# A change to a kernel

A Trainium2 kernel in raw Bass. Each change is traced through the code before it is run; then its result is given, and at the end why.

## The inputs

From the reference program:

~~~python
D_MODEL = 1024
BATCH = 1
SEQ = 256
DEPTH = 2
GRID_W = 64
CTX_LEN = 256
N_MIXERS = 2
N_HEADS = 16
HEAD_DIM = D_MODEL // N_HEADS
NA_KH = 8
NA_KW = 16
NA_QCB = NA_KW
NA_KCB = 2 * NA_KW
WA_KV_HEADS = 4
WA_GROUPS = N_HEADS // WA_KV_HEADS
WA_WINDOW = 128
WA_BLOCK = 128
D_FF = 2816
FFN_RES = 0.5
ROPE_BASE = 10000.0
N_MOD = 9
ALPHA = (2 * DEPTH) ** 0.25
BETA = (8 * DEPTH) ** -0.25
LN_EPS = 1e-5
NEG_INF = -1e30
N_NA_LAYERS = (DEPTH + 1) // 2
N_WA_LAYERS = DEPTH // 2
EPS = 1e-6
FFN_DIM = 1408
Q_BLOCK = 128
SB_HEADS = 4
SB_HEAD_DIM = 64
SB_WIDTH = SB_HEADS * SB_HEAD_DIM
ML_HEADS = 4
ML_HEAD_DIM = 128
ML_WIDTH = ML_HEADS * ML_HEAD_DIM
ML_CHUNK = 128
ML_CONV = 4
ML_FORGET_BIAS_LO = 3.0
ML_FORGET_BIAS_HI = 6.0
MLA_HEADS = 4
MLA_NOPE = 64
MLA_ROPE = 32
MLA_QK = MLA_NOPE + MLA_ROPE
MLA_V = 64
MLA_WIDTH = MLA_HEADS * MLA_V
MLA_Q_RANK = 256
MLA_KV_RANK = 128
ROPE_THETA = 10000.0
N_BRANCH = 3
N_IN = sum(w for _, w in SEGMENTS)
_drawn_inputs = setup_inputs
def setup_inputs(seed=0):
    out = dict(first_inputs(seed))
    for name, value in second_inputs(seed + 1).items():
        if name != "x":
            out[name + "_2"] = value
    return out
def setup_inputs(seed=0):
    import zlib
    import numpy as np
    out = dict(_drawn_inputs(seed))
    spreads = {}
    factors = {'b_mod': 4.81,
     'na_rpb': 8.0,
     'wa_sinks': 8.0,
     'ffn1_norm_2': 4.368,
     'mix_norm_2': 3.165,
     'ml_conv_b_2': 50.69,
     'ml_out_norm_2': 7.252,
     'mla_q_norm_2': 8.0,
     'mla_kv_norm_2': 8.0,
     'mla_q_gain_2': 8.0,
     'mla_k_gain_2': 8.0,
     'ffn2_norm_2': 5.486}
    for name, (base, spread) in spreads.items():
        noise = np.random.default_rng([zlib.crc32(name.encode()), seed]).standard_normal(out[name].shape)
        drawn = base * np.exp(spread * noise) if base else spread * noise
        out[name] = __import__('jax').numpy.asarray(drawn.astype(out[name].dtype))
    for name, factor in factors.items():
        out[name] = (out[name] * factor).astype(out[name].dtype)
    return out
~~~

## The kernel

This version passes the check below. Parts that the changes do not touch are left out, as marked.

~~~python
from contextlib import ExitStack
import numpy as np
import concourse.bass as bass
from concourse import mybir
P = 128
D = 1024
KC = D // P
S = 256
T2 = 2 * S
FF = 2816
HALF = FF // 2
FC = HALF // P
FF2 = 1408
NH = 16
HD = 64
GRID_W = 64
# ... lines 17 to 20 left out
N_MOD = 9
MOD_CHUNKS = 2 * N_MOD * KC
START_CHUNKS = 2 * KC
# ... lines 24 to 26 left out
QK = 96
# ... lines 28 to 37 left out
        self.sem, self.name, self.book, self.n = sem, name, book, 0
    def up(self, label=None):
        self.n += 1
        if label is not None:
            self.book[(self.name, label)] = self.n
        return self.sem, 1
    def here(self):
        return self.sem, self.n
    def at(self, *label):
        label = label[0] if len(label) == 1 else label
        if (self.name, label) not in self.book:
            self.book.setdefault("missing", set()).add((self.name, label))
        return self.sem, self.book.get((self.name, label), 1)
def columns(*widths):
    at, out = 0, {}
# ... lines 53 to 58 left out
CONSTW, N_CONSTW = columns(("rope_cos", S), ("rope_sin", S))
# ... lines 60 to 73 left out
        at, n = cols[name]
# ... lines 75 to 125 left out
        self.array, self.index, self.n, self.kc = array, index, n, kc
        self.size = kc * 256
def plan():
    phases = {}
    def ffn(name, arrays, at, halves):
        for half in range(halves):
# ... lines 132 to 135 left out
    for j, what in enumerate("qkv"):
# ... lines 137 to 152 left out
    for ph in phases.values():
        ph.u0 = u
        u += ph.n
    return phases
def build(nc, A, book):
    phases = plan()
# ... lines 159 to 161 left out
    def sb(name, shape, dt=F32, scope=ctx):
        return scope.enter_context(nc.sbuf_tensor(name, shape, dt))
    def sem(name):
        return ctx.enter_context(nc.semaphore(name))
    def tally(name):
        return Tally(sem(name), name, book)
    banks = ctx.enter_context(nc.psum_tensor("banks", [P, 8, 512], F32))
    raw = [sb(f"raw{i}", [P, FC * 256]) for i in range(2)]
    whi = [sb(f"whi{i}", [P, FC * 256], F32R) for i in range(2)]
    wlo = [sb(f"wlo{i}", [P, FC * 256], F32R) for i in range(2)]
    h = sb("h", [P, KC, T2])
    squares = sb("squares", [P, 2, T2])
    sums = sb("sums", [P, 2, T2])
    scaled = sb("scaled", [P, 2, T2])
    full_u = sb("full_u", [P, 2, T2])
    rstd = sb("rstd", [P, T2])
    var = sums[:, 0]
# ... lines 179 to 193 left out
    gA = sb("gA", [P, 6, KC], scope=block1)
    bA = sb("bA", [P, 6, KC], scope=block1)
    uhi = sb("uhi", [P, KC, T2], F32R, scope=block1)
    ulo = sb("ulo", [P, KC, T2], F32R, scope=block1)
# ... lines 198 to 253 left out
    window_tables = mod_slot[:, 0, 0:N_CONSTW]
    window_mask = squares[:].rearrange("p a b -> p (a b)")
    def c(name):
        table, cols = next((t, n) for t, n in ((k1, CONST1), (window_tables, CONSTW), (k2, CONST2)) if name in n)
        at, n = cols[name]
        return table[:, at:at + n]
    def vec2(l, name, k=0, n=1):
        at = VEC2[name][0] + k
        return v2[:, l, at:at + n]
    ident = c("ident")
    landed = [sem("weights_landed_0"), sem("weights_landed_1")]
    hi_done = sem("weights_hi_done")
# ... lines 266 to 271 stand in the diff
    scale_used = sem("start_scale_weights_used")
    c_cols_loaded = sem("modulation_columns_loaded")
    mod_done = sem("modulation_products_done")
    window_loaded = sem("window_tables_loaded")
    mask_loaded = sem("window_mask_loaded")
    crow_loaded = sem("modulation_inputs_loaded")
    inputs_loaded = sem("inputs_loaded")
    block2_loaded = sem("block2_inputs_loaded")
    mla_loaded = sem("mla_weights_loaded")
    bias_loaded = [[sem(f"na_bias_loaded_{i}_{side}") for side in range(2)] for i in range(2)]
    stored = sem("output_stored")
    f_silu, f_hi, f_split = sem("ffn_silu_done"), sem("ffn_hidden_hi_done"), sem("ffn_hidden_split_done")
    PE_, ACT_, DVE_, POOL_ = tally("pe_step"), tally("act_step"), tally("dve_step"), tally("pool_step")
# ... lines 285 to 295 left out
    after_norm = [ph for name, ph in phases.items() if name.endswith((".in0", ".q", ".z"))]
    split_early = {ph.u0 + 1 for ph in after_norm}
    def split_hi(act, u, it=None, early=False):
        if u >= n_units or (it is None and u in split_early and not early):
            return
        act.wait_ge(landed[u % 2], plus(16 * (u // 2 + 1), 16, it))
        if u >= 2:
            act.wait_ge(product, plus(2 * (u - 1), 4, it))
        act.copy(whi[u % 2][:, 0:unit_size[u]], raw[u % 2][:, 0:unit_size[u]]).then_inc(hi_done, 1)
    def split_lo(dve, u, it=None, early=False):
        if u >= n_units or (it is None and u in split_early and not early):
            return
        n = unit_size[u]
        dve.wait_ge(hi_done, plus(u + 1, 2, it))
        dve.tensor_tensor(wlo[u % 2][:, 0:n], raw[u % 2][:, 0:n], whi[u % 2][:, 0:n].bitcast(F32),
                          ALU.subtract).then_inc(lo_done, 1)
    def sweep(e, ph, one, tail=0):
        first = min(2, ph.n)
# ... lines 314 to 322 left out
    def start_unit(pe, u, it=None, per=2):
        pe.wait_ge(lo_done, plus(u + 1, per, it))
        if u >= 2:
            pe.wait_ge(evicted, plus(u - 1, per, it))
    def bank(u, half):
        return 2 * (u % 2) + half
    def cols(t, u, k, a, b):
        return t[u % 2][:, k * 256 + a:k * 256 + b]
    def feature_major(pe, u, half, chunks, x_hi, x_lo, T, out=None, arrived=None):
        out = banks[:, bank(u, half), 0:T] if out is None else out
        for n, k in enumerate(chunks):
            if arrived is not None:
                pe.wait_ge(*arrived(k))
            w_hi, w_lo = cols(whi, u, k, half * P, half * P + P), cols(wlo, u, k, half * P, half * P + P)
            pe.matmul(out, w_hi, x_hi[:, k, 0:T], start=(n == 0), stop=False)
# ... lines 338 to 343 stand in the diff
        for k in range(KC):
            pe.wait_ge(*DVE_.at("u", s, k))
            for v in (u,):
                for half in range(2):
                    out = banks[:, bank(v, half), 0:T]
                    w_hi, w_lo = (cols(t, v, k, half * P, half * P + P) for t in (whi, wlo))
                    pe.matmul(out, w_hi, x_hi[:, k, 0:T], start=(k == 0), stop=False)
                    pe.matmul(out, w_hi, x_lo[:, k, 0:T], start=False, stop=False)
                    mm = pe.matmul(out, w_lo, x_hi[:, k, 0:T], start=False, stop=(k == KC - 1))
                    if k == KC - 1:
                        mm.then_inc(product, 1)
# ... lines 355 to 361 left out
    MOD_FIRST = {"L0.ffn0.in0": 16, "L0.ffn0.out0": 32, "L0.ffn0.in1": 40, "L0.q": 56, "L0.k": 64, "L0.ffn1.in0": 72,
# ... lines 363 to 368 left out
    def mod_loads(pool, name):
        first = MOD_FIRST[name]
        count = 2 * KC if ".in" in name else KC
        if first == START_CHUNKS:
            for n in range(first, first + 2):
                mod_load(pool, n)
            first, count = first + 2, count - 2
# ... lines 376 to 378 left out
    def mod_products(dve, n, it=None, source=None, ready=None):
        source_of_start = source is not None
        source = mod_slot[:, n % 2] if source is None else source
        ready = (mod_landed[n % 2], plus(16 * ((n - START_CHUNKS) // 2 + 1), 32, it)) if ready is None else ready
# ... lines 383 to 385 left out
        for v in range(2):
            before = 2 * (n if source_of_start else n - KC) + v
# ... lines 388 to 437 left out
        first, last = chunks[0] * KC, (chunks[-1] + 1) * KC
        mv = mods[:].rearrange("p l m v -> p (l m) v")[:, first:last]
        at = VEC1["b_mod"][0]
        bias = v1[:, at + first:at + last].rearrange("p (m o) -> p m o", o=1)
# ... lines 442 to 453 left out
        for what, s in zip(parts[0::2], parts[1::2]):
# ... lines 455 to 477 left out
    VECTORS_AFTER = {
# ... lines 479 to 498 left out
        for half in range(2):
            act.copy(scale_rows()[:, half * T2:(half + 1) * T2], banks[0:2, 4 + half, :])\
                .then_inc(*ACT_.up("scale rows"))
        split_hi(act, 1, early=True)
# ... lines 503 to 505 left out
        for cc in ccs:
# ... lines 507 to 510 left out
    def sums_pool(pool, s, T, source, mean):
        for cc in range(KC - 1):
            if mean:
                pool.wait_ge(*source(cc))
                if cc == 0:
                    pool.tensor_copy(sums[:, 0, 0:T], h[:, 0, 0:T]).then_inc(*POOL_.up(("sum", s, cc)))
                else:
                    pool.wait_ge(*POOL_.at("sum", s, cc - 1))
                    pool.tensor_tensor(sums[:, 0, 0:T], sums[:, 0, 0:T], h[:, cc, 0:T], ALU.add)\
                        .then_inc(*POOL_.up(("sum", s, cc)))
            pool.wait_ge(*ACT_.at("sq", s, cc))
            if cc == 0:
                pool.tensor_copy(sums[:, 1, 0:T], squares[:, 0, 0:T]).then_inc(*POOL_.up(("sq sum", s, cc)))
            else:
                pool.wait_ge(*POOL_.at("sq sum", s, cc - 1))
                pool.tensor_tensor(sums[:, 1, 0:T], sums[:, 1, 0:T], squares[:, cc % 2, 0:T], ALU.add)\
                    .then_inc(*POOL_.up(("sq sum", s, cc)))
    def means_pe(pe, s, T, source):
        def mean_of(bank_, summed, x, ready):
            pe.matmul(banks[:, bank_, 0:T], c("mean1024"), summed, start=True, stop=False)
            pe.wait_ge(*ready)
            return pe.matmul(banks[:, bank_, 0:T], c("mean1024"), x, start=False, stop=True)
        if source is not None:
            pe.wait_ge(*POOL_.at("sum", s, KC - 2))
            mean_of(4, sums[:, 0, 0:T], h[:, KC - 1, 0:T], source(KC - 1)).then_inc(*PE_.up(("mean", s)))
        pe.wait_ge(*POOL_.at("sq sum", s, KC - 2))
        mean_of(5, sums[:, 1, 0:T], squares[:, (KC - 1) % 2, 0:T], ACT_.at("sq", s, KC - 1))\
            .then_inc(*PE_.up(("means", s)))
# ... lines 539 to 558 left out
        dve.tensor_scalar(var[:, 0:T], var[:, 0:T], 0.0, None, ALU.max).then_inc(*DVE_.up(("var", s)))
        for cc in range(CENTRED_EARLY):
# ... lines 561 to 564 left out
    def layer_input_act(act, s, T, ready, scale, shift, x_hi, src=None):
        for cc in range(KC):
# ... lines 567 to 577 left out
            act.activation(full_u[:, cc % 2, 0:S], x[:, 0:S], ACT.Identity, scale=scale(cc, 0),
                           bias=shift(cc, 0)).then_inc(*ACT_.up(("full", s, cc)))
    def full_ctx_pool(pool, s):
        for cc in range(KC):
# ... lines 582 to 599 left out
    def residual_pool(pool, s, T):
        if s < 5:
            full_ctx_pool(pool, s)
            pool.wait_ge(*POOL_.at("full", s, KC - 1))
        for cc in range(KC):
            pool.wait_ge(*ACT_.at("full", s, cc))
            if s == 0:
                pool.tensor_scalar(h[:, cc, 0:T], h[:, cc, 0:T], ALPHA, None, ALU.mult)\
                    .then_inc(*POOL_.up(("h", s, cc)))
            else:
                pool.tensor_scalar(h[:, cc, 0:T], h[:, cc, 0:T], gA[:, s - 1, cc:cc + 1],
# ... lines 611 to 616 stand in the diff
        return lambda cc, kind: vS0[:, s, cc, kind:kind + 1]
    def norm1_dve(dve, s, T):
        if s in TAKES:
            split_lo(dve, TAKES[s].u0 + 1, early=True)
        centre_dve(dve, s, T)
        dve.wait_ge(*ACT_.at("rstd", s))
        for cc in range(KC + 1):
            if cc < KC:
                dve.wait_ge(*DVE_.at("centred", s, cc))
                dve.tensor_tensor(h[:, cc, 0:T], h[:, cc, 0:T], rstd[:, 0:T], ALU.mult)\
                    .then_inc(*DVE_.up(("n", s, cc)))
            if cc < KC - CENTRED_EARLY:
                centre_chunk(dve, s, T, cc + CENTRED_EARLY)
            if cc and s < 6:
                low_dve(dve, s, T, cc - 1, uhi, ulo)
    def norm1_act(act, s, T):
        rstd_act(act, s, T, True)
        if s < 6:
            layer_input_act(act, s, T, lambda cc: DVE_.at("n", s, cc), scale1(s), shift1(s), uhi)
            return
        for cc in range(KC):
            act.wait_ge(*DVE_.at("n", s, cc))
            act.activation(h[:, cc, 0:T], h[:, cc, 0:T], ACT.Identity, scale=vS1[:, s, cc, 0:1],
                           bias=vS0[:, s, cc, 0:1]).then_inc(*ACT_.up(("h", s, cc)))
# ... lines 641 to 653 left out
        at = VEC2[name][0]
# ... lines 655 to 661 left out
        for cc in range(KC + 1):
# ... lines 663 to 678 left out
        for cc in range(KC):
# ... lines 680 to 685 left out
        for cc in range(KC + 1):
# ... lines 687 to 697 left out
    seen, at = {}, 0
    for name, ph in phases.items():
# ... lines 700 to 702 left out
    WIDE = dict(hi=fhi, lo=flo, a=silu_a, full=hidden)
    NARROW = dict(hi=f2hi, lo=f2lo, a=silu_a2, full=hidden2)
    folded_seen, at = {}, 0
# ... lines 706 to 709 left out
        ph = phases[name]
# ... lines 711 to 721 left out
    def folded_in_dve(dve, name, s, buf):
        ph = phases[name]
        def one(u, i, it):
# ... lines 725 to 733 left out
            dve.tensor_tensor(buf["full"][:, u % 2, 0:S], banks[:, bank(u, 1), 0:S], rstd[:, 0:S], ALU.mult)                .then_inc(evicted, 1)
            dve.wait_ge(evicted, plus(u + 1, 2, it))
            dve.wait_ge(f_silu, plus(f + 1, 2, it))
            dve.tensor_tensor(buf["full"][:, u % 2, 0:S], buf["a"][:, u % 2, 0:S], buf["full"][:, u % 2, 0:S],
                              ALU.mult).then_inc(f_full, 1)
            if it is not None or u + 1 < ph.u0 + ph.n:
                split_lo(dve, u + 2, it)
            dve.wait_ge(f_hi, plus(f + 1, 2, it))
            dve.tensor_tensor(buf["lo"][:, i, 0:S], buf["full"][:, u % 2, 0:S],
                              buf["hi"][:, i, 0:S].bitcast(F32), ALU.subtract).then_inc(f_split, 1)
        sweep(dve, ph, one, 2)
# ... lines 745 to 750 stand in the diff
                    means_pe(pe, s, S, None)
                return
            start_unit(pe, u, it)
            for half in range(2):
                feature_major(pe, u, half, range(KC), x_hi, x_lo, T).then_inc(product, 1)
        sweep(pe, ph, one)
    def ffn_in_act(act, name, T, buf):
        ph = phases[name]
# ... lines 759 to 768 left out
    def ffn_in_dve(dve, name, T, buf):
        ph = phases[name]
        def one(u, i, it):
            f = seen[name] + u - ph.u0
            split_lo(dve, u + 1, it)
            dve.wait_ge(product, plus(2 * u + 2, 4, it))
# ... lines 775 to 777 left out
            dve.tensor_tensor(buf["full"][:, u % 2, 0:T], buf["a"][:, u % 2, 0:T], banks[:, bank(u, 1), 0:T],
                              ALU.mult).then_inc(evicted, 1)
            dve.wait_ge(f_hi, plus(f + 1, 2, it))
            dve.tensor_tensor(buf["lo"][:, i, 0:T], buf["full"][:, u % 2, 0:T],
                              buf["hi"][:, i, 0:T].bitcast(F32), ALU.subtract).then_inc(f_split, 1)
            if it is not None and name in MOD_FIRST:
                for n in range(2):
# ... lines 785 to 805 stand in the diff
            split_hi(act, ph.u0 + i + 1)
            if s in FOLDED:
                for cc in (2 * i, 2 * i + 1):
                    act.wait_ge(*last_evicted(ph)(cc))
                    folded_hi_act(act, s, cc)
            if s is None:
                continue
            if i < ph.n - 1:
                squares_act(act, s, T, last_evicted(ph), (2 * i, 2 * i + 1))
                continue
            act.preload_act_table_set("natural_log_exp_and_others")
            squares_act(act, s, T, last_evicted(ph), (KC - 2,))
            if s not in FOLDED:
                split_hi(act, (TAKES[s] if s in TAKES else TAKES[s + 1]).u0 + 1, early=True)
# ... lines 820 to 826 stand in the diff
                for cc in (2 * i - 2, 2 * i - 1):
                    folded_lo_dve(dve, s, cc)
            for half in range(2):
                cc = 2 * i + half
                dve.wait_ge(product, 2 * u + half + 1)
                if ready is not None:
                    dve.wait_ge(*ready(cc))
                for kind, a, b in kinds(T):
                    ins = dve.scalar_tensor_tensor(h[:, cc, a:b], banks[:, bank(u, half), a:b], gated_by(cc, kind),
                                                   h[:, cc, a:b], ALU.mult, ALU.add)
                if half == 0 and i == ph.n - 1:
                    ins.then_inc(*DVE_.up(("half of last unit", ph.u0)))
            ins.then_inc(evicted, 1)
# ... lines 840 to 845 stand in the diff
            split_lo(dve, TAKES[s].u0 + 1, early=True)
    def gate1(s):
        return lambda cc, kind: vG[:, s, cc, kind:kind + 1]
    def block1_ffn(engine, e, tag, s, T):
        after = dict(s=s + 1, T=T)
# ... lines 851 to 872 stand in the diff
        if n >= 2:
            pe.wait_ge(*ACT_.at(tag, "exp", n - 2))
        for side, t in enumerate(steps[n]["tiles"]):
            pe.matmul(banks[:, score_bank(n, side), 0:steps[n]["n"]], t["q"], t["k"], start=True, stop=True)\
                .then_inc(*PE_.up((tag, "scores", n)))
    def attention_pe(pe, tag, steps):
# ... lines 879 to 888 left out
        def values(n):
# ... lines 890 to 893 left out
            last = t["n"] // P - 1
            for j in range(last + 1):
                for side, tile in enumerate(t["tiles"]):
                    p0, a = tile["at"]
# ... lines 898 to 909 left out
    def exps_act(act, tag, steps, n):
        w = steps[n]["n"]
        for side, t in enumerate(steps[n]["tiles"]):
# ... lines 913 to 916 left out
            act.activation(probs(n, side)[:, 0:w], banks[:, score_bank(n, side), 0:w], ACT.Exp, scale=-1.0,
                           bias=small[:, i:i + 1], accum_out=small[:, 4 + i:5 + i])\
# ... lines 919 to 1004 left out
                    tiles[-1]["added ready"] = POOL_.at("bias", hd) if t == 0 else None
                steps.append(step(tiles, group=ck, chunk=ck, first=(t == 0), last=(t == 3), width=T2, most=T2))
        return steps
    def wa_steps():
        steps = []
        for ck in range(KC):
            for t in range(2):
                tiles = []
                for side in range(2):
# ... lines 1014 to 1020 left out
                        v=[vv[:, kt, kv * HD:(kv + 1) * HD] for kt in range(4)], at=(p0, t * P)))
                    tiles[-1]["added ready"] = (mask_loaded, 16)
                steps.append(step(tiles, group=ck, chunk=ck, first=(t == 0), last=(t == 1), width=S, most=T2))
        return steps
    def qkv_pe(pe, tag, s, Tq):
# ... lines 1026 to 1034 stand in the diff
                    feature_major(pe, ph.u0 + i, half, range(KC), uhi, ulo, T).then_inc(product, 1)
                if tag == "L1":
                    at = 2 * (i - 1) if what == "q" else KC - 2
                    wa_rope_pe(pe, (at, at + 1))
        ph = phases[f"{tag}.v"]
# ... lines 1040 to 1050 left out
    def before_v_tile_pe(pe, tag, tile):
# ... lines 1052 to 1063 left out
        if tile == 4:
            pe.wait_ge(evicted, phases["L1.v"].u0)
            scores_pe(pe, tag, wa_steps(), 1)
    def qkv_act(act, tag, Tq):
        for what, T, dst, scale in (("q", Tq, qT, -HD ** -0.5), ("k", T2, kT, 1.0)):
            ph = phases[f"{tag}.{what}"]
            for i in range(ph.n):
                u = ph.u0 + i
                split_hi(act, u + 1)
                for half in range(2):
# ... lines 1074 to 1079 stand in the diff
            split_hi(act, u + 1)
            for half in range(2):
                if tag == "L0" and i == ph.n - 1:
                    exps_act(act, tag, na_steps(), half)
                act.wait_ge(product, 2 * u + half + 1)
                ins = act.copy(vv[:, 2 * half:2 * half + 2, i * 256:(i + 1) * 256],
                               banks[:, bank(u, half), :].rearrange("p (t n) -> p t n", t=2))
            ins.then_inc(evicted, 1)
    def qkv_dve(dve, tag):
        done = 0
        for what in "qkv":
            name = f"{tag}.{what}"
            ph = phases[name]
            for i in range(ph.n):
                split_lo(dve, ph.u0 + i + 1)
# ... lines 1095 to 1100 stand in the diff
            vectors_after(dve, name)
    def qkv_done(e, tag):
        ph = phases[f"{tag}.v"]
        e.wait_ge(evicted, ph.u0 + ph.n)
    def rope_chunk(j):
        return qT[:, j, 0:S] if j < KC else kT[:, j - KC, 0:S]
    def wa_rope_pe(pe, chunks):
        for j in chunks:
            pe.wait_ge(evicted, phases["L1.q"].u0 + j // 2 + 1)
            if j >= 4:
                pe.wait_ge(*DVE_.at("rotated", j - 4))
            pe.matmul(banks[:, 4 + j % 4, 0:S], c("rope_perm"), rope_chunk(j), start=True, stop=True)\
                .then_inc(*PE_.up(("swapped", j)))
    def wa_rope_dve(dve, units_done):
        chunks = {2: (0, 1), 3: (2, 3), 4: (4, 5), 5: (6, 7, 8, 9)}.get(units_done, ())
        for j in chunks:
            x = rope_chunk(j)
            t = sums[:, j % 2, 0:S]
            dve.wait_ge(window_loaded, 16)
# ... lines 1120 to 1123 left out
            dve.tensor_tensor(x, x, t, ALU.add).then_inc(*DVE_.up(("rotated", j)))
    def bias_pool(pool):
# ... lines 1126 to 1133 left out
        for ck in range(KC):
            for side in range(2):
                pool.wait_ge(bias_loaded[ck % 2][side], 16 * (ck // 2 + 1))
                bias = na_bias[ck % 2][:, side, :].rearrange("p (r c) -> p r c", c=GRID_W)
                pool.tensor_tensor(bias, mask, bias, ALU.subtract).then_inc(*POOL_.up(("bias", 2 * ck + side)))
# ... lines 1139 to 1144 left out
    def early(l, k):
# ... lines 1146 to 1150 left out
    LF, CUM, FTOT, R_, M_, RMAX, NEGM, EXPARG, EXPS, DEN, RDEN, SS, MNEW, ABS = 0, 1, 2, 3, 4, 5, 6, 7, 9, 11, 13, 14, 15, 16
# ... lines 1152 to 1209 left out
        act.activation(e, e, ACT.Exp, scale=-1.0).then_inc(*ACT_.up())
        act.wait_ge(*ACT_.here())
        act.activation(e, e, ACT.Ln, bias=c("one")).then_inc(*ACT_.up(("sb ln", l, r)))
# ... lines 1213 to 1315 left out
        act.activation(ab, ab, ACT.Exp, scale=-1.0).then_inc(*ACT_.up())
        act.wait_ge(*ACT_.here())
        act.activation(ab, ab, ACT.Ln, bias=c("one")).then_inc(*ACT_.up(("ml ln", l)))
# ... lines 1319 to 1356 left out
        act.activation(slot(SS), slot(SS), ACT.Ln, scale=1 / 128, bias=c("rms_eps")).then_inc(*ACT_.up())
        act.wait_ge(*ACT_.here())
        act.activation(slot(SS), slot(SS), ACT.Exp, scale=-0.5).then_inc(*ACT_.up(("ml rms", l)))
# ... lines 1360 to 1387 left out
        tt, up = dve.tensor_tensor, DVE_.up
# ... lines 1389 to 1426 left out
        tt, up = dve.tensor_tensor, DVE_.up
# ... lines 1428 to 1539 left out
        act.activation(ckv_rstd, var_, ACT.Exp, scale=-0.5).then_inc(*ACT_.up(("mla rms", l)))
# ... lines 1541 to 1553 left out
        act.activation(q_heads, q, ACT.Copy, scale=vec2(l, "q_gain")[0:QK]).then_inc(*ACT_.up())
# ... lines 1555 to 1559 left out
        act.activation(slot(QSCALE), slot(QSCALE), ACT.Exp, scale=-0.5).then_inc(*ACT_.up(("mla q scale", l)))
# ... lines 1561 to 1681 left out
        ph = phases[f"M{l}.z"]
# ... lines 1683 to 1747 left out
        ph = phases[f"M{l}.z"]
# ... lines 1749 to 1828 left out
        ph = phases[f"M{l}.z"]
# ... lines 1830 to 1897 left out
        ph = phases[f"M{l}.ffn0.out0"]
# ... lines 1899 to 1909 left out
        up, TURN, MAGIC = DVE_.up, 2 * np.pi, float(1.5 * 2 ** 23)
        first = float(np.float32(6.28125))
# ... lines 1912 to 1942 left out
        ph = phases[f"M{l}.merge"]
# ... lines 1944 to 1957 left out
        for half in range(2):
# ... lines 1959 to 1961 left out
        ph = phases[f"M{l}.merge"]
# ... lines 1963 to 1978 left out
        for half in range(2):
# ... lines 1980 to 1983 left out
    def merge_dve(dve, l):
        ph = phases[f"M{l}.merge"]
        for i in range(ph.n):
# ... lines 1987 to 1995 left out
            for half in range(2):
                dve.wait_ge(product, 2 * u + half + 1)
                for b in range(3):
                    src = banks[:, bank(u, half), b * S:(b + 1) * S] if b < 2 else banks[:, 4 + half, 0:S]
                    ins = dve.tensor_tensor(gated[:, half, b, :], gate[:, 2 * b + half, :], src, ALU.mult)
# ... lines 2001 to 2006 left out
        ph = phases[f"M{l}.merge"]
# ... lines 2008 to 2020 left out
    def _(sp):
# ... lines 2022 to 2025 left out
        sp.dma_start(h[:], A["x"]).then_inc(inputs_loaded, 16)
        sp.dma_start(v2[:], A["vec2"]).then_inc(vec2_loaded, 16)
        for name, ph in phases.items():
            sweep_loads(sp, ph)
        sp.wait_ge(evicted, n_units)
        sp.dma_start(A["out"], h[:, :, 0:S]).then_inc(stored, 16)
        sp.wait_ge(stored, 16)
    @block.tensor
    def _(pe):
        mod_start_pe(pe)
        block1_ffn("pe", pe, "L0.ffn0", 0, T2)
# ... lines 2037 to 2044 stand in the diff
        qkv_done(pe, "L1")
        attention_pe(pe, "L1", wa_steps())
        out_pe(pe, "L1.wo", S, uhi, ulo, lambda k: DVE_.at("L1", "out", k))
        means_pe(pe, 5, S, last_evicted(phases["L1.wo"]))
        block1_ffn("pe", pe, "L1.ffn1", 5, S)
        for l in range(2):
# ... lines 2051 to 2058 left out
            ffn_out_pe(pe, f"M{l}.ffn1.out0", S, NARROW)
    @block.scalar
    def _(act):
        start_act(act)
# ... lines 2063 to 2078 stand in the diff
        out_act(act, "L1.wo", 5, S)
        norm1_act(act, 5, S)
        block1_ffn("act", act, "L1.ffn1", 5, S)
        last_norm1_act(act, 6)
        squares_act(act, 7, S, lambda cc: DVE_.at("h", 6, cc), range(KC))
        for dst, src in ((k2, "const2"), (rows2, "rows2"), (positions, "positions")):
            act.dma_start(dst[:], A[src]).then_inc(block2_loaded, 16)
# ... lines 2086 to 2100 left out
    def _(dve):
        mod_start_dve(dve)
        for cc in range(KC):
            low_dve(dve, 0, T2, cc, uhi, ulo)
# ... lines 2105 to 2119 stand in the diff
        norm1_dve(dve, 5, S)
        block1_ffn("dve", dve, "L1.ffn1", 5, S)
        last_norm1_dve(dve, 6)
        for l in range(2):
# ... lines 2124 to 2134 left out
            out_dve(dve, f"M{l}.ffn1.out0", S, half_gate, None, s + 3 if l == 0 else None)
    @block.gpsimd
    def _(pool):
        for n in range(KC):
# ... lines 2139 to 2156 stand in the diff
        block1_ffn("pool", pool, "L1.ffn1", 5, S)
        for l in range(2):
            s = 7 + 3 * l
            if l == 0:
# ... lines 2161 to 2168 left out
def units(w, chunks=None):
# ... lines 2170 to 2252 left out
        A, arrays = {}, {}
# ... lines 2254 to 2262 left out
~~~

## The check

Each version is built for the chip and then run in the instruction-level simulator with its race detector on. The run must end, and the outputs must be finite and agree with the reference within bounds. A version can fail by a data race, a semaphore race, a deadlock, NaN or inf, wrong values, a read of memory that it has not written, or a refusal by the build. The simulator fills memory that was never written with NaN and refuses most reads of bytes that still belong to an earlier tile. The race detector takes semaphore waits and drains, with what follows from them, as order. Queue order serves between TensorE's matmuls and transposes, except in the row-tile case below; on another engine it does not order a compute instruction's write after an earlier compute instruction's read, whatever the distance. It also counts as data races, when nothing orders them, two engines on one PSUM bank and 32-partition quadrant, reads included; two matmuls from different row tiles of one tiling mode into one bank and quadrant; and two Pool instructions in which different Q7 cores both read or both write the same 16 partitions, the cores being counted from each operand's start partition. A wait on an engine's compute instruction covers its earlier compute instructions. Most reads of SBUF or PSUM bytes last written under another tensor's name are refused, padding included.

## Change 1, to the kernel above

~~~diff
--- before.py
+++ after.py
@@ -266,6 +266,7 @@
     lo_done = sem("weights_lo_done")
     product = sem("product_done")
     evicted = sem("product_evicted")
+    latent_product = sem("latent_product_done")
     mod_landed = [sem("modulation_weights_landed_0"), sem("modulation_weights_landed_1")]
     shift_landed = [sem(f"start_shift_weights_landed_{i}") for i in range(START_SLOTS)]
     scale_landed = [sem(f"start_scale_weights_landed_{i}") for i in range(START_SLOTS)]
@@ -338,6 +339,64 @@
             pe.matmul(out, w_hi, x_lo[:, k, 0:T], start=False, stop=False)
             mm = pe.matmul(out, w_lo, x_hi[:, k, 0:T], start=False, stop=(n == len(chunks) - 1))
         return mm
+    PARTS = ((0, S), (S, T2))
+    def part_product(pe, u, half, k, x_hi, x_lo, part, start, stop):
+        a, b = PARTS[part]
+        out = banks[:, bank(u, half), a:b]
+        w_hi, w_lo = cols(whi, u, k, half * P, half * P + P), cols(wlo, u, k, half * P, half * P + P)
+        pe.matmul(out, w_hi, x_hi[:, k, a:b], start=start, stop=False)
+        pe.matmul(out, w_hi, x_lo[:, k, a:b], start=False, stop=False)
+        return pe.matmul(out, w_lo, x_hi[:, k, a:b], start=False, stop=stop)
+    def part_unit(pe, u, half, chunks, x_hi, x_lo, part):
+        for k in range(chunks):
+            mm = part_product(pe, u, half, k, x_hi, x_lo, part, k == 0, k == chunks - 1)
+        return mm
+    def out_in_parts_pe(pe, ph, chunks, x_hi, x_lo, s):
+        u2, u3 = ph.u0 + 2, ph.u0 + 3
+        for u in (u2, u3):
+            start_unit(pe, u)
+            for half in range(2):
+                part_unit(pe, u, half, chunks, x_hi, x_lo, 0).then_inc(latent_product, 1)
+        for half in range(2):
+            part_unit(pe, u2, half, chunks, x_hi, x_lo, 1).then_inc(product, 1)
+            if half == 0:
+                part_means_pe(pe, s, 0)
+        for half in range(2):
+            part_unit(pe, u3, half, chunks, x_hi, x_lo, 1).then_inc(product, 1)
+    def part_means_pe(pe, s, part):
+        a, b = PARTS[part]
+        for bank_, summed, last, ready, name in (
+                (4, sums[:, 0, a:b], h[:, KC - 1, a:b], h_ready(s, KC - 1, part), "mean"),
+                (5, sums[:, 1, a:b], squares[:, (KC - 1) % 2, a:b], ACT_.at("sq", s, KC - 1, part), "means")):
+            pe.wait_ge(*POOL_.at("sum" if name == "mean" else "sq sum", s, KC - 2, part))
+            pe.matmul(banks[:, bank_, a:b], c("mean1024"), summed, start=True, stop=False)
+            pe.wait_ge(*ready)
+            pe.matmul(banks[:, bank_, a:b], c("mean1024"), last, start=False, stop=True)\
+                .then_inc(*PE_.up((name, s, part)))
+    def first_latents_pe(pe, u, s):
+        start_unit(pe, u)
+        for k in range(KC):
+            pe.wait_ge(*DVE_.at("u", s, k, 0))
+            for half in range(2):
+                mm = part_product(pe, u, half, k, uhi, ulo, 0, k == 0, k == KC - 1)
+                if s == 4 and k == KC - 1:
+                    mm.then_inc(product, 1)
+            if k == 3:
+                part_means_pe(pe, s, 1)
+    def first_two_units_pe(pe, ph, s):
+        u0, u1 = ph.u0, ph.u0 + 1
+        first_latents_pe(pe, u0, s)
+        start_unit(pe, u1)
+        for half in range(2):
+            part_unit(pe, u1, half, KC, uhi, ulo, 0)
+        for k in range(KC):
+            pe.wait_ge(*DVE_.at("u", s, k, 1))
+            for half in range(2):
+                mm = part_product(pe, u0, half, k, uhi, ulo, 1, k == 0, k == KC - 1)
+                if k == KC - 1:
+                    mm.then_inc(product, 1)
+        for half in range(2):
+            part_unit(pe, u1, half, KC, uhi, ulo, 1).then_inc(product, 1)
     def first_unit(pe, ph, s, x_hi, x_lo, T):
         u = ph.u0
         start_unit(pe, u)
@@ -611,6 +670,183 @@
                                    bA[:, s - 1, cc:cc + 1], ALU.mult, ALU.add).then_inc(*POOL_.up(("h", s, cc)))
     def last_evicted(ph):
         return lambda cc: (DVE_.at("half of last unit", ph.u0) if cc == KC - 2 else (evicted, ph.u0 + cc // 2 + 1))
+    def out_of(s):
+        return phases[{1: "L0.ffn0.out1", 2: "L0.wo", 3: "L0.ffn1.out1", 4: "L1.ffn0.out1"}[s]]
+    def h_ready(s, cc, part):
+        u = out_of(s).u0 + cc // 2
+        if cc < 4 or (part == 1 and cc % 2):
+            return evicted, u + 1
+        return DVE_.at("h part", s, cc, part)
+    def late_adds(s):
+        return (0, 2) if s == 2 else (1, 5)
+    def add_part_dve(dve, s, cc, part, gated_by, ready):
+        a, b = PARTS[part]
+        u, half = out_of(s).u0 + cc // 2, cc % 2
+        if part:
+            dve.wait_ge(product, 2 * u + half + 1)
+        else:
+            dve.wait_ge(latent_product, 4 * (s - 1) + cc - 3)
+        dve.wait_ge(*ready(cc))
+        ins = dve.scalar_tensor_tensor(h[:, cc, a:b], banks[:, bank(u, half), a:b], gated_by(cc, part),
+                                       h[:, cc, a:b], ALU.mult, ALU.add)
+        if part and half:
+            ins.then_inc(evicted, 1)
+        else:
+            ins.then_inc(*DVE_.up(("h part", s, cc, part)))
+    def part_var_dve(dve, s, part):
+        a, b = PARTS[part]
+        dve.wait_ge(*ACT_.at("mean2", s, part))
+        dve.wait_ge(*PE_.at("means", s, part))
+        dve.tensor_tensor(var[:, a:b], banks[:, 5, a:b], var[:, a:b], ALU.subtract).then_inc(*DVE_.up())
+        dve.wait_ge(*DVE_.here())
+        dve.tensor_scalar(var[:, a:b], var[:, a:b], 0.0, None, ALU.max).then_inc(*DVE_.up(("var", s, part)))
+    def part_centre_dve(dve, s, cc, part):
+        a, b = PARTS[part]
+        dve.wait_ge(*h_ready(s, cc, part))
+        dve.tensor_tensor(h[:, cc, a:b], h[:, cc, a:b], banks[:, 4, a:b], ALU.subtract)\
+            .then_inc(*DVE_.up(("centred", s, cc, part)))
+    def part_scale_dve(dve, s, cc, part):
+        a, b = PARTS[part]
+        dve.wait_ge(*DVE_.at("centred", s, cc, part))
+        dve.tensor_tensor(h[:, cc, a:b], h[:, cc, a:b], rstd[:, a:b], ALU.mult)\
+            .then_inc(*DVE_.up(("n", s, cc, part)))
+    def part_low_dve(dve, s, cc, part):
+        a, b = PARTS[part]
+        dve.wait_ge(*ACT_.at("u hi", s, cc, part))
+        dve.wait_ge(*POOL_.at("full", s, cc, part))
+        dve.tensor_tensor(ulo[:, cc, a:b], full_u[:, cc % 2, a:b], uhi[:, cc, a:b].bitcast(F32), ALU.subtract)\
+            .then_inc(*DVE_.up(("u", s, cc, part)))
+    def norm_in_parts_dve(dve, s, gated_by, ready):
+        u0 = out_of(s).u0
+        split_lo(dve, u0 + 3)
+        for cc in range(4, KC):
+            add_part_dve(dve, s, cc, 0, gated_by, ready)
+        add_part_dve(dve, s, 4, 1, gated_by, ready)
+        part_var_dve(dve, s, 0)
+        for cc in range(4):
+            part_centre_dve(dve, s, cc, 0)
+        add_part_dve(dve, s, 5, 1, gated_by, ready)
+        for cc in range(4, KC):
+            part_centre_dve(dve, s, cc, 0)
+        split_lo(dve, u0 + 4)
+        dve.wait_ge(*ACT_.at("rstd", s, 0))
+        for cc in range(KC + 1):
+            if cc < KC:
+                part_scale_dve(dve, s, cc, 0)
+            if cc:
+                part_low_dve(dve, s, cc - 1, 0)
+            if cc in late_adds(s):
+                add_part_dve(dve, s, 6 + late_adds(s).index(cc), 1, gated_by, ready)
+        split_lo(dve, u0 + 5, early=True)
+        if s < 4:
+            context_norm_dve(dve, s, range(KC))
+    def context_norm_dve(dve, s, ccs):
+        if ccs[0] == 0:
+            part_var_dve(dve, s, 1)
+            for cc in range(4):
+                part_centre_dve(dve, s, cc, 1)
+            dve.wait_ge(*ACT_.at("rstd", s, 1))
+        for cc in ccs:
+            part_scale_dve(dve, s, cc, 1)
+            if cc < 4:
+                part_centre_dve(dve, s, cc + 4, 1)
+            if cc > ccs[0]:
+                part_low_dve(dve, s, cc - 1, 1)
+        part_low_dve(dve, s, ccs[-1], 1)
+    def part_square_act(act, s, cc, part):
+        a, b = PARTS[part]
+        act.wait_ge(*h_ready(s, cc, part))
+        act.wait_ge(*POOL_.at("sq sum", s, cc - 2, part if cc > 5 else None))
+        act.activation(squares[:, cc % 2, a:b], h[:, cc, a:b], ACT.Square).then_inc(*ACT_.up(("sq", s, cc, part)))
+    def part_rstd_act(act, s, part):
+        a, b = PARTS[part]
+        act.wait_ge(*PE_.at("mean", s, part))
+        act.activation(var[:, a:b], banks[:, 4, a:b], ACT.Square).then_inc(*ACT_.up(("mean2", s, part)))
+        act.wait_ge(*DVE_.at("var", s, part))
+        act.activation(var[:, a:b], var[:, a:b], ACT.Ln, bias=c("ln_eps")).then_inc(*ACT_.up())
+        act.wait_ge(*ACT_.here())
+        act.activation(rstd[:, a:b], var[:, a:b], ACT.Exp, scale=-0.5).then_inc(*ACT_.up(("rstd", s, part)))
+    def part_hi_act(act, s, cc, part):
+        a, b = PARTS[part]
+        act.wait_ge(*DVE_.at("n", s, cc, part))
+        act.activation(uhi[:, cc, a:b], h[:, cc, a:b], ACT.Identity, scale=scale1(s)(cc, part),
+                       bias=shift1(s)(cc, part)).then_inc(*ACT_.up(("u hi", s, cc, part)))
+    def norm_in_parts_act(act, s):
+        u0 = out_of(s).u0
+        for i in range(2):
+            split_hi(act, u0 + i + 1)
+            for cc in (2 * i, 2 * i + 1):
+                act.wait_ge(evicted, u0 + i + 1)
+                if cc >= 2:
+                    act.wait_ge(*POOL_.at("sq sum", s, cc - 2, None))
+                act.activation(squares[:, cc % 2, :], h[:, cc, :], ACT.Square).then_inc(*ACT_.up(("sq", s, cc, None)))
+        split_hi(act, u0 + 3)
+        for cc in (4, 5, 6):
+            part_square_act(act, s, cc, 0)
+        act.preload_act_table_set("natural_log_exp_and_others")
+        part_square_act(act, s, 7, 0)
+        part_square_act(act, s, 4, 1)
+        part_rstd_act(act, s, 0)
+        split_hi(act, u0 + 4)
+        part_square_act(act, s, 5, 1)
+        for cc in range(KC):
+            part_hi_act(act, s, cc, 0)
+            if cc in late_adds(s):
+                n = late_adds(s).index(cc)
+                part_square_act(act, s, 6 + n, 1)
+                if n:
+                    split_hi(act, u0 + 5, early=True)
+        if s < 4:
+            context_norm_act(act, s, range(KC))
+    def context_norm_act(act, s, ccs):
+        if ccs[0] == 0:
+            part_rstd_act(act, s, 1)
+        for cc in ccs:
+            part_hi_act(act, s, cc, 1)
+    def part_sums_pool(pool, s, cc, part):
+        a, b = (0, T2) if part is None else PARTS[part]
+        before = None if cc <= 4 else part
+        pool.wait_ge(*h_ready(s, cc, part))
+        if cc == 0:
+            pool.tensor_copy(sums[:, 0, a:b], h[:, 0, a:b]).then_inc(*POOL_.up(("sum", s, cc, part)))
+        else:
+            pool.wait_ge(*POOL_.at("sum", s, cc - 1, before))
+            pool.tensor_tensor(sums[:, 0, a:b], sums[:, 0, a:b], h[:, cc, a:b], ALU.add)\
+                .then_inc(*POOL_.up(("sum", s, cc, part)))
+        pool.wait_ge(*ACT_.at("sq", s, cc, part))
+        if cc == 0:
+            pool.tensor_copy(sums[:, 1, a:b], squares[:, 0, a:b]).then_inc(*POOL_.up(("sq sum", s, cc, part)))
+        else:
+            pool.wait_ge(*POOL_.at("sq sum", s, cc - 1, before))
+            pool.tensor_tensor(sums[:, 1, a:b], sums[:, 1, a:b], squares[:, cc % 2, a:b], ALU.add)\
+                .then_inc(*POOL_.up(("sq sum", s, cc, part)))
+    def part_full_pool(pool, s, cc, part):
+        a, b = PARTS[part]
+        pool.wait_ge(*DVE_.at("n", s, cc, part))
+        if cc >= 2:
+            pool.wait_ge(*DVE_.at("u", s, cc - 2, part))
+        pool.tensor_scalar(full_u[:, cc % 2, a:b], h[:, cc, a:b], scale1(s)(cc, part), shift1(s)(cc, part),
+                           ALU.mult, ALU.add).then_inc(*POOL_.up(("full", s, cc, part)))
+    def norm_in_parts_pool(pool, s):
+        for cc in range(4):
+            part_sums_pool(pool, s, cc, None)
+        for cc in (4, 5, 6):
+            part_sums_pool(pool, s, cc, 0)
+        for cc in (4, 5):
+            part_sums_pool(pool, s, cc, 1)
+        for cc in range(KC):
+            part_full_pool(pool, s, cc, 0)
+            if cc == late_adds(s)[0]:
+                part_sums_pool(pool, s, 6, 1)
+        for cc in range(KC):
+            part_full_pool(pool, s, cc, 1)
+        T = T2 if s < 4 else S
+        for cc in range(KC):
+            for part in range(T // S):
+                pool.wait_ge(*ACT_.at("u hi", s, cc, part))
+                pool.wait_ge(*POOL_.at("full", s, cc, part))
+            pool.tensor_scalar(h[:, cc, 0:T], h[:, cc, 0:T], gA[:, s - 1, cc:cc + 1],
+                               bA[:, s - 1, cc:cc + 1], ALU.mult, ALU.add).then_inc(*POOL_.up(("h", s, cc)))
     def scale1(s):
         return lambda cc, kind: vS1[:, s, cc, kind:kind + 1]
     def shift1(s):
@@ -745,6 +981,10 @@
     def ffn_in_pe(pe, name, s, T, x_hi, x_lo):
         ph = phases[name]
         def one(u, i, it):
+            if T == T2 and s and ph in after_norm and u <= ph.u0 + 1:
+                if u == ph.u0:
+                    first_two_units_pe(pe, ph, s)
+                return
             if ph in after_norm and u == ph.u0:
                 first_unit(pe, ph, s, x_hi, x_lo, T)
                 if s in FOLDED:
@@ -785,21 +1025,25 @@
                     mod_products(dve, MOD_FIRST[name] + 2 * ((u - ph.u0) % 2) + n, it)
         sweep(dve, ph, one)
         vectors_after(dve, name)
-    def ffn_out_pe(pe, name, T, buf):
+    def ffn_out_pe(pe, name, T, buf, s=None):
         ph, before = phases[name], seen[name.replace("out", "in")]
-        for i in range(ph.n):
+        for i in range(ph.n if s is None else 2):
             start_unit(pe, ph.u0 + i)
             for half in range(2):
                 feature_major(pe, ph.u0 + i, half, range(FC), buf["hi"], buf["lo"], T,
                               arrived=(lambda k: (f_split, before + k + 1)) if i + half == 0 else None)\
                     .then_inc(product, 1)
-    def out_pe(pe, name, T, x_hi, x_lo, arrived):
+        if s is not None:
+            out_in_parts_pe(pe, ph, FC, buf["hi"], buf["lo"], s)
+    def out_pe(pe, name, T, x_hi, x_lo, arrived, s=None):
         ph = phases[name]
-        for i in range(ph.n):
+        for i in range(ph.n if s is None else 2):
             start_unit(pe, ph.u0 + i)
             for half in range(2):
                 feature_major(pe, ph.u0 + i, half, range(KC), x_hi, x_lo, T,
                               arrived=arrived if i + half == 0 else None).then_inc(product, 1)
+        if s is not None:
+            out_in_parts_pe(pe, ph, KC, x_hi, x_lo, s)
     def out_act(act, name, s=None, T=None):
         ph = phases[name]
         for i in range(ph.n):
@@ -820,7 +1064,7 @@
             squares_act(act, s, T, last_evicted(ph), (KC - 1,))
     def out_dve(dve, name, T, gated_by, ready, s=None):
         ph = phases[name]
-        for i in range(ph.n):
+        for i in range(2 if s in (1, 2, 3, 4) else ph.n):
             u = ph.u0 + i
             split_lo(dve, u + 1)
             if s in FOLDED and i:
@@ -840,6 +1084,8 @@
             if name in MOD_FIRST:
                 for n in range(2):
                     mod_products(dve, MOD_FIRST[name] + 2 * i + n)
+        if s in (1, 2, 3, 4):
+            norm_in_parts_dve(dve, s, gated_by, ready)
         if s in FOLDED:
             for cc in (KC - 2, KC - 1):
                 folded_lo_dve(dve, s, cc)
@@ -851,22 +1097,35 @@
         if engine == "pe":
             for half in range(2):
                 ffn_in_pe(e, f"{tag}.in{half}", s, T, uhi, ulo)
-                ffn_out_pe(e, f"{tag}.out{half}", T, WIDE)
-            means_pe(e, s + 1, T, last_evicted(phases[f"{tag}.out1"]))
+                ffn_out_pe(e, f"{tag}.out{half}", T, WIDE, s + 1 if half and T == T2 else None)
+            if T == S:
+                means_pe(e, s + 1, T, last_evicted(phases[f"{tag}.out1"]))
         if engine == "act":
             for half in range(2):
                 ffn_in_act(e, f"{tag}.in{half}", T, WIDE)
-                out_act(e, f"{tag}.out{half}", **(after if half else {}))
+                if half and T == T2:
+                    norm_in_parts_act(e, s + 1)
+                else:
+                    out_act(e, f"{tag}.out{half}", **(after if half else {}))
         if engine == "dve":
             for half in range(2):
                 ffn_in_dve(e, f"{tag}.in{half}", T, WIDE)
                 out_dve(e, f"{tag}.out{half}", T, gate1(s),
-                        last_evicted(phases[f"{tag}.out0"]) if half else lambda cc: POOL_.at("h", s, cc))
+                        last_evicted(phases[f"{tag}.out0"]) if half else lambda cc: POOL_.at("h", s, cc),
+                        s + 1 if half and T == T2 else None)
         if engine == "pool":
             for part in ("in0", "out0", "in1"):
                 if f"{tag}.{part}" in MOD_FIRST:
                     mod_loads(e, f"{tag}.{part}")
-            sums_pool(e, s + 1, T, last_evicted(phases[f"{tag}.out1"]), True)
+            if T == T2:
+                if s == 3:
+                    window_load(e)
+                norm_in_parts_pool(e, s + 1)
+            else:
+                sums_pool(e, s + 1, T, last_evicted(phases[f"{tag}.out1"]), True)
+    def window_load(pool):
+        pool.wait_ge(mod_done, 2 * (MOD_CHUNKS - KC))
+        pool.dma_start(window_tables, A["const_wa"]).then_inc(window_loaded, 16)
     def score_bank(n, side):
         return 4 * ((n + 1) % 2) + side
     def scores_pe(pe, tag, steps, n):
@@ -1026,9 +1285,15 @@
         for what, T in (("q", Tq), ("k", T2)):
             ph = phases[f"{tag}.{what}"]
             first = 0
-            if what == "q":
-                first_unit(pe, ph, s, uhi, ulo, T)
+            if what == "q" and Tq == T2:
+                first_two_units_pe(pe, ph, s)
+                first = 2
+            elif what == "q":
+                first_latents_pe(pe, ph.u0, s)
                 first = 1
+            elif Tq == S:
+                for k in range(KC):
+                    pe.wait_ge(*DVE_.at("u", s, k, 1))
             for i in range(first, ph.n):
                 start_unit(pe, ph.u0 + i)
                 for half in range(2):
@@ -1074,6 +1339,8 @@
                     act.wait_ge(product, 2 * u + half + 1)
                     ins = act.activation(dst[:, 2 * i + half, 0:T], banks[:, bank(u, half), 0:T], ACT.Copy, scale=scale)
                 ins.then_inc(evicted, 1)
+                if tag == "L1" and what == "q":
+                    context_norm_act(act, 4, range(2 * i, 2 * i + 2))
         ph = phases[f"{tag}.v"]
         for i in range(ph.n):
             u = ph.u0 + i
@@ -1095,6 +1362,8 @@
                 if name in MOD_FIRST:
                     for n in range(2):
                         mod_products(dve, MOD_FIRST[name] + 2 * i + n)
+                if name == "L1.q":
+                    context_norm_dve(dve, 4, range(2 * i, 2 * i + 2))
                 if tag == "L1":
                     wa_rope_dve(dve, done)
                 done += 1
@@ -2037,8 +2306,7 @@
         qkv_pe(pe, "L0", 1, T2)
         qkv_done(pe, "L0")
         attention_pe(pe, "L0", na_steps())
-        out_pe(pe, "L0.wo", T2, uhi, ulo, lambda k: DVE_.at("L0", "out", k))
-        means_pe(pe, 2, T2, last_evicted(phases["L0.wo"]))
+        out_pe(pe, "L0.wo", T2, uhi, ulo, lambda k: DVE_.at("L0", "out", k), 2)
         block1_ffn("pe", pe, "L0.ffn1", 2, T2)
         block1_ffn("pe", pe, "L1.ffn0", 3, T2)
         qkv_pe(pe, "L1", 4, S)
@@ -2063,16 +2331,12 @@
         act.wait_ge(*DVE_.at("shift", 1))
         layer_input_act(act, 0, T2, None, scale1(0), shift1(0), uhi)
         block1_ffn("act", act, "L0.ffn0", 0, T2)
-        norm1_act(act, 1, T2)
         qkv_act(act, "L0", T2)
         act.wait_ge(mod_done, MODS_BEFORE_ATTENTION)
         attention_act(act, "L0", na_steps(), uhi, 2)
-        out_act(act, "L0.wo", 2, T2)
-        norm1_act(act, 2, T2)
+        norm_in_parts_act(act, 2)
         block1_ffn("act", act, "L0.ffn1", 2, T2)
-        norm1_act(act, 3, T2)
         block1_ffn("act", act, "L1.ffn0", 3, T2)
-        norm1_act(act, 4, T2)
         qkv_act(act, "L1", S)
         act.wait_ge(mod_done, 2 * (MOD_CHUNKS - KC))
         attention_act(act, "L1", wa_steps(), uhi, 0)
@@ -2105,15 +2369,11 @@
             if cc == 1:
                 split_lo(dve, 1, early=True)
         block1_ffn("dve", dve, "L0.ffn0", 0, T2)
-        norm1_dve(dve, 1, T2)
         qkv_dve(dve, "L0")
         attention_dve(dve, "L0", na_steps(), uhi, ulo)
-        out_dve(dve, "L0.wo", T2, gate1(1), lambda cc: POOL_.at("h", 1, cc))
-        norm1_dve(dve, 2, T2)
+        out_dve(dve, "L0.wo", T2, gate1(1), lambda cc: POOL_.at("h", 1, cc), 2)
         block1_ffn("dve", dve, "L0.ffn1", 2, T2)
-        norm1_dve(dve, 3, T2)
         block1_ffn("dve", dve, "L1.ffn0", 3, T2)
-        norm1_dve(dve, 4, T2)
         qkv_dve(dve, "L1")
         attention_dve(dve, "L1", wa_steps(), uhi, ulo)
         out_dve(dve, "L1.wo", S, gate1(4), lambda cc: POOL_.at("h", 4, cc))
@@ -2139,18 +2399,12 @@
             shift_load(pool, n)
         residual_pool(pool, 0, T2)
         block1_ffn("pool", pool, "L0.ffn0", 0, T2)
-        residual_pool(pool, 1, T2)
         for what in "qk":
             mod_loads(pool, f"L0.{what}")
         bias_pool(pool)
-        sums_pool(pool, 2, T2, last_evicted(phases["L0.wo"]), True)
-        residual_pool(pool, 2, T2)
+        norm_in_parts_pool(pool, 2)
         block1_ffn("pool", pool, "L0.ffn1", 2, T2)
-        residual_pool(pool, 3, T2)
         block1_ffn("pool", pool, "L1.ffn0", 3, T2)
-        pool.wait_ge(mod_done, 2 * (MOD_CHUNKS - KC))
-        pool.dma_start(window_tables, A["const_wa"]).then_inc(window_loaded, 16)
-        residual_pool(pool, 4, S)
         pool.dma_start(window_mask[:, 0:5 * P], A["const_wm"]).then_inc(mask_loaded, 16)
         sums_pool(pool, 5, S, last_evicted(phases["L1.wo"]), True)
         residual_pool(pool, 5, S)
~~~

### Trace

1. The diff, hunk by hunk.
- New semaphore `latent_product`.
- New PE helpers: products by column part (0:256 latents, 256:512 context) into banks 0 to 3; `part_means_pe` into banks 4 and 5; waits on `lo_done`, `evicted`, tallies.
- New DVE, ACT and Pool norm in parts: `h`, `sums`/`var`, `squares`, `rstd`, `full_u`, `uhi`, `ulo`, banks 4 and 5.
- `ffn_in_pe`: `first_two_units_pe` for s=2,3.
- `ffn_out_pe`, `out_pe`, `out_dve`: units 2 and 3 go by parts.
- `block1_ffn`: routing; `window_load` moved ahead of norm 4.
- `qkv_pe`, `qkv_act`, `qkv_dve`: first units by parts; context norm of s=4 spread over `L1.q`.
- Engine programs: `norm1_*`, `means_pe`, `sums_pool`, `residual_pool` for s=1 to 4 removed.

2. Banks 0 to 3 in `out_in_parts_pe`. u2 and u3 differ in parity, so `bank(u, half)` gives two separate pairs. PE order: u2 part 0 (h0, h1), u3 part 0 (h0, h1), u2 part 1 h0, `part_means_pe(s, 0)`, u2 part 1 h1, u3 part 1. DVE reads part 0 of these banks for cc=4..7 after `latent_product` reaches `4 * (s - 1) + cc - 3`: s=1 gives 1..4, s=4 gives 13..16, four increments per norm, so the counts agree.

3. Question: is the DVE read of `banks[:, bank(u2, 0), 0:256]` (cc=4, part 0) ordered with the PE write of `banks[:, bank(u2, 0), 256:512]`? Both cover 128 partitions of one bank. The Trainium skill, "PSUM — Partial Sum Buffer", states that different columns of one bank and quadrant still collide between engines, and the check counts this as a race. PE waits before u2 part 1 h0: `start_unit(u2)` (`lo_done >= u2+1`, `evicted >= u0+1`) and `start_unit(u3)` (`lo_done >= u3+1`, `evicted >= u0+2`). `evicted = u0+2` comes from unit u0+1 in the `out_dve` loop. `lo_done = u3+1` comes from `split_lo(dve, u0 + 3)`, the first line of `norm_in_parts_dve`, which stands before `add_part_dve(dve, s, 4, 0, ...)`. No wait lies between `part_unit(..., 0).then_inc(latent_product, 1)` and `part_unit(pe, u2, half, chunks, x_hi, x_lo, 1)`. In the other direction the DVE add waits for `latent_product >= 1` (s=1), raised by the first part-0 group only, and for `ready(4)`, which is `evicted` of `out0` (or the Pool's h of norm 1 for s=2). Neither side follows the other: two engines on bank(u2, 0) with no order.

4. The other three banks. u2 part 1 h1 follows `part_means_pe(s, 0)`, whose wait `h_ready(s, 7, 0)` is `DVE_.at("h part", s, 7, 0)`; that covers the adds cc=4..7 of part 0, so bank(u2, 1) and both u3 banks are closed by that wait. Only half 0 of u2 is issued before it. The part-1 reads wait on `product >= 2*u+half+1`; increments come in the order u2 h0, u2 h1, u3 h0, u3 h1, matching.

5. `start=True` on part 1 clears the written bits of the whole bank, but the part-0 group is complete and only bits are cleared, not data. In `first_latents_pe` the two halves use separate banks, and `part_means_pe` uses 4 and 5, so each open group owns its bank. Values are unaffected.

6. Bank 4, part 0. ACT reads it in `part_rstd_act` after `PE_.at("mean", s, 0)` and raises "mean2". DVE reads bank 5 after "mean2" and "means", then bank 4 in `part_centre_dve`, later on DVE than the wait on "mean2". ACT and DVE on bank 4 are ordered by that wait. For part 1, `part_var_dve(dve, s, 1)` again precedes every centring.

7. `part_means_pe(s, 1)` writes columns 256:512 of banks 4 and 5 at k=3 of `first_latents_pe`, after `DVE_.at("u", s, 3, 0)`. All part-0 centrings and the part-0 variance come earlier on DVE than `part_low_dve(3, 0)`, and a wait covers earlier instructions. Closed.

8. `var` is `sums[:, 0]`. ACT writes `var[:, 0:256]` after "mean", which follows the PE read of `sums[:, 0, 0:256]`. The Pool's part-1 sums touch 256:512 only. Centring of `h` part 0 follows "means", which follows the Pool sum at cc=6 and the ACT square at cc=7. No overlap is left open.

9. Deadlock, s=1 with `late_adds` (1, 5). DVE add (4,1) needs u2 h0 part 1, issued before the means. `part_means_pe(0)` needs Pool sum (6,0) and ACT sq (7,0), which need only part-0 adds. ACT sq (4,1) waits "sq sum" (2, None); sq (6,1) waits "h part" (6,1), issued after scale and low at cc=1; low(0) needs "u hi" (0,0) and Pool full (0,0), both earlier in their queues. `split_hi(u0+4)` waits `product >= 2*(u0+3)`, u2 h1 part 1, which follows the means; ACT has passed `rstd` by then and DVE reaches `split_lo(u0+4)` afterwards. `first_latents_pe` needs `evicted >= u0+3` from add (5,1). At k=3 it needs "sq" (7,1), after add (7,1) at cc=5; DVE reaches cc=5 with "u hi" (4,0) and full (4,0), which precede. Add (7,1) needs u3's products, already issued. `split_hi(u0+5)` waits `2*(u0+4)`, likewise issued. For s=2 with (0, 2) the adds come earlier and the chain holds. No cycle appears.

10. Next phase's banks. Unit u0+4 reuses u2's banks after `evicted >= u0+3`; u0+5 reuses u3's after `evicted >= u0+4`, raised by add (7,1). Both readers are finished. Evictions there wait on `product`, raised only after part 1, except for s=4, where T is 256 and `product` is raised on part 0.

11. `full_u` slot reuse is guarded by `DVE_.at("u", s, cc - 2, part)`. `wa_rope_dve` writes `sums[:, j % 2, 0:S]`, latent columns, after the part-0 variance. `window_load` keeps its `mod_done` wait; whether the earlier position can be met depends on `MOD_FIRST` lines that are left out. The mask load into `squares` follows the Pool's wait on "n" of part 1, after the means read `squares`. Operands are legal: Pool touches SBUF only, and each DVE instruction has at most one PSUM input.

12. Weighing. The unordered pair of step 3, DVE reading bank(u2, 0) while PE writes its other columns, exists on every schedule and is first met at s=1, in `L0.ffn0.out1`. No deadlock, wrong value or refusal shows in the printed lines. The forecast is a data race, as a PSUM bank conflict.

Verdict before the run: it fails with a data race (chance of passing: 7 in 100).

### Result

The version failed with a data race.

~~~text
PsumBankConflict: PSUM bank conflict (core 0): PE WRITE(banks) and the earlier DVE READ(banks) both use PSUM bank 0, partitions 0-31, and nothing orders them: the earlier instruction is DVE instruction #230 and engine PE is only synchronized with DVE instructions through #229.
Prior Instruction I-18754 : DVE TensorScalarPtr wait:S[product_evicted]>=14 out=[dt.float32@h_set+2048:[[4096, 128], [1, 256]]] in=[dt.float32@banks_set:[[4096, 128], [1, 256]], dt.float32@vG_set+8:[[96, 128], [1, 1]], dt.float32@h_set+2048:[[4096, 128], [1, 256]]] op0=AluOpType.mult reverse0=False op1=AluOpType.add reverse1=False apply_transpose=False is_tensor_scalar_addr=False is_scalar_tensor_tensor=True is_tensor_tensor_scan=False negate_second_output=False  update:S[dve_step]++1
Current Instruction I-1928 :  PE Matmult out=[dt.float32@banks_set+256:[[4096, 128], [1, 256]]] in=[dt.float32r@fhi_set+256:[[5632, 128], [1, 256]], dt.float32r@whi0_set:[[2816, 128], [1, 128]]] start_tensor_calc=True stop_tensor_calc=False tile_size=(128, 128) tile_position=(0, 0) 
~~~

## Trying a fix

Step 3 found this fault: DVE #230 is `add_part_dve(dve, 1, 4, 0, ...)`, reading `banks_set`; PE writes `banks_set+256`, same bank 0, knowing DVE only through #229. PE must wait for that add. The same slip stands in `wa_rope_pe`: chunks 0 and 1 write banks 4 and 5 unordered after norm 4's context reads.

~~~diff
--- before.py
+++ after.py
@@ -358,4 +358,5 @@
             for half in range(2):
                 part_unit(pe, u, half, chunks, x_hi, x_lo, 0).then_inc(latent_product, 1)
+        pe.wait_ge(*DVE_.at("h part", s, 4, 0))
         for half in range(2):
             part_unit(pe, u2, half, chunks, x_hi, x_lo, 1).then_inc(product, 1)
@@ -1377,4 +1378,6 @@
         for j in chunks:
             pe.wait_ge(evicted, phases["L1.q"].u0 + j // 2 + 1)
+            if j == 0:
+                pe.wait_ge(*DVE_.at("centred", 4, KC - 1, 1))
             if j >= 4:
                 pe.wait_ge(*DVE_.at("rotated", j - 4))
~~~

The first wait puts the cc=4 latent add before PE's context write; that add needs only part-0 products already issued. The second waits for the last context centring of norm 4, which follows "mean2" and the variance, so banks 4 and 5 are free. DVE reaches it in `L1.q` at i=1, needing nothing that PE issues after the wait. No count changes. Left-out lines and a hidden race elsewhere remain the risk. Chance of passing: 77 in 100.

The patched version passed the check.

The pass confirms that the message's pair is now ordered; the version was not run on a chip. The patch cures the fault. The cc=4 add also waits on `ready(4)`, so part-0 products are not all that it needs, but nothing in that wait depends on what PE issues after its new wait. It gives up the overlap of u2's first context group with the cc=4 latent add. No run tested the `wa_rope_pe` hunk alone, so that race rests on the printed lines. Its wait also delays the first rope chunk until norm 4's context is centred. The patched lines leave no other such place in view.

## Why change 1 failed

The rule is in the message and in the Trainium skill, "PSUM — Partial Sum Buffer": two engines on one bank and quadrant collide even at disjoint columns. Where the two overlap in time, a chip raises `PSUM_COLLISION` and the reader can get wrong data. In the passing kernel DVE read a bank after `product`, and PE rewrote it only after `evicted` in `start_unit`.

The trace in hindsight. Step 3 decided it, with the right pair, first met at s=1.

The trace named no second fault and likely missed one, which no run showed by itself: for s=4, `wa_rope_pe` writes `banks[:, 4 + j % 4, 0:S]` at j=0 after waits on `evicted` and `lo_done` that the context norm does not precede, while `part_rstd_act` and `part_centre_dve` of part 1 read bank 4 during `L1.q`. Steps 6, 7 and 11 never set these side by side.

Step 11 left `window_load` resting on left-out `MOD_FIRST` lines. The patched version keeps its earlier position and ran to the end, so the wait on `mod_done` can be met there.

To carry over. When a change splits one PSUM bank into column parts produced at different times, list for each bank the waits that order the later part's matmuls and the other engine's accesses to the earlier part, one way or the other; disjoint columns give no protection on the same bank and quadrant.
